# A change to a kernel

A Trainium2 kernel in raw Bass. Each change is traced through the code before it is run; then its result is given, and at the end why.

## The inputs

From the reference program:

~~~python
D_MODEL = 1024
BATCH = 1
SEQ = 1024
DEPTH = 2
GRID_W = 64
CTX_LEN = 256
ROPE_THETA = 10000.0
Q_BLOCK = 128
EPS = 1e-6
HALF_WIDTH = D_MODEL // 2
A_HEAD_DIM = 64
A_HEADS = HALF_WIDTH // A_HEAD_DIM
A_KV_HEADS = 2
A_WIDTH = A_HEADS * A_HEAD_DIM
A_KV_WIDTH = A_KV_HEADS * A_HEAD_DIM
B_HEAD_DIM = 128
B_HEADS = HALF_WIDTH // B_HEAD_DIM
B_WIDTH = B_HEADS * B_HEAD_DIM
B_CONV = 3
B_CHUNK = 128
IN_EVEN = A_WIDTH + 2 * A_KV_WIDTH + 4 * B_WIDTH + 4 * B_HEADS
MIX_EVEN = A_WIDTH + B_WIDTH
C_HEAD_DIM = 64
C_V_DIM = 2 * C_HEAD_DIM
C_HEADS = HALF_WIDTH // C_V_DIM
C_WIDTH = C_HEADS * C_V_DIM
D_HEADS = 4
D_Q_LORA = 256
D_KV_LORA = 128
D_NOPE = 64
D_ROPE = 32
D_V_DIM = HALF_WIDTH // D_HEADS
D_WIDTH = D_HEADS * D_V_DIM
IN_ODD = 3 * C_WIDTH + D_Q_LORA + D_KV_LORA + D_ROPE
MIX_ODD = C_WIDTH + D_WIDTH
N_EXPERTS = 32
N_GROUPS = 4
TOP_K = 2
D_EXPERT = 512
MOE_BLOCK = 128
kernel_name = "hybrid_gqa_mlstm_diffattn_mla_moe_prefix_dit"
~~~

The reference program's inputs, by name, type and shape:

~~~text
x: float32 [1, 1024, 1024]
c: float32 [1, 1024]
ctx: float32 [1, 256, 1024]
c_ctx: float32 [1024]
w_ada: float32 [2, 1024, 6144]
b_ada: float32 [2, 6144]
g_mix: float32 [2, 1024]
g_ffn: float32 [2, 1024]
e_w_in: float32 [1, 1024, 2832]
e_w_out: float32 [1, 1024, 1024]
e_g_q: float32 [1, 64]
e_g_k: float32 [1, 64]
e_conv_w: float32 [1, 3, 1024]
e_conv_b: float32 [1, 1024]
e_b_gates: float32 [1, 16]
e_g_h: float32 [1, 512]
o_w_in: float32 [1, 1024, 1952]
o_w_out: float32 [1, 1024, 1024]
o_g_qc: float32 [1, 64]
o_g_kc: float32 [1, 64]
o_lam: float32 [1, 4, 64]
o_g_sub: float32 [1, 128]
o_g_cq: float32 [1, 256]
o_w_uq: float32 [1, 256, 384]
o_g_ckv: float32 [1, 128]
o_w_ukv: float32 [1, 128, 768]
o_g_qd: float32 [1, 96]
o_g_kd: float32 [1, 96]
w_router: float32 [1024, 32]
b_router: float32 [32]
w1: float32 [2, 32, 1024, 512]
w3: float32 [2, 32, 1024, 512]
w2: float32 [2, 32, 512, 1024]
~~~

## The kernel

This version passes the check below. Parts that the changes do not touch are left out, as marked.

~~~python
import math
from contextlib import ExitStack
import numpy as np
import concourse.bass as bass
from concourse import mybir
F32 = mybir.dt.float32
I32 = mybir.dt.int32
U32 = mybir.dt.uint32
F32R = mybir.dt.float32r
ALU = mybir.AluOpType
ACT = mybir.ActivationFunctionType
AX = mybir.AxisListType
P = 128
D = 1024
KD = D // P
SEQ, CTX = 1024, 256
T = SEQ + CTX
NT, NTC = T // P, CTX // P
NTL = NT - NTC
PAIRS = NT // 2
GRID_W = 64
EPS = 1e-6
AH, AD, AKV = 8, 64, 2
BH, BD = 4, 128
AW, AKW, BW = AH * AD, AKV * AD, BH * BD
IN_EVEN = AW + 2 * AKW + 4 * BW + 4 * BH
CH, CD, CV = 4, 64, 128
# ... lines 28 to 32 left out
NE, NG, DE = 32, 4, 512
# ... lines 34 to 37 left out
AHEAD = 4
LISTW = MAXB + 2 * AHEAD
YB = -(-(MAXB + AHEAD - 1) * UNIT // P)
RING = 20
CHUNKS = 6
FIXED = 2
EARLY_SLOTS = 8
# ... lines 45 to 49 left out
class Count:
    def __init__(self, nc, name):
        self.sem, self.base, self.k = nc.alloc_semaphore(name), 0, 0
    def up(self, k=1):
        self.k += k
        return self.sem, k
    def now(self):
        return self.sem, self.base + self.k
    def but(self, n):
        return self.sem, self.base + self.k - n
    def turn(self, i, per):
        if i is None:
            return
        self.start = self.base + self.k if not hasattr(self, "start") or self.start is None else self.start
        self.base, self.k, self.per = self.start + i * per, 0, per
    def turned(self, turns):
        assert self.k == self.per, (self.k, self.per)
        self.base, self.k, self.start = self.start + turns * self.per, 0, None
# ... lines 68 to 93 left out
RSTD_1, RSTD_N = 6, 8
COLS_A = 96
COL_C, COL_CC, COL_GMIX, COL_GFFN, COL_CW, COL_CB = 0, 8, 16, 32, 48, 72
COLS_B = 80
V_SH1, V_SC1, V_G1, V_SH2, V_SC2, V_G2 = range(6)
NCHUNK = 2 * 6 * D // 512
EARLY = 2 * D // 512
LAST = range(NCHUNK - 8, NCHUNK)
# ... lines 102 to 114 left out
def ada_load(eng, A, q, dst, done):
    layer, col = q // (NCHUNK // 2), q % (NCHUNK // 2) * 512
# ... lines 117 to 126 left out
def modulation(nc, g, A, L):
    with nc.cleanup_on_exit():
        last = nc.alloc_sbuf_tensor("wa_last", [P, KD * 512], F32)
        zT, qT = (ap[:, :, :].rearrange("p a t -> p (a t)") for ap in (L.zT, L.qT))
# ... lines 131 to 133 left out
        th = nc.alloc_sbuf_tensor("th", [P, 2 * KD], F32)
# ... lines 135 to 141 left out
        turned, tanh_done, silu_done, picked = (nc.alloc_semaphore(n) for n in ("turned", "tanh_done", "silu_done", "picked"))
        x_sq = nc.alloc_semaphore("mod_x_sq")
        mod_mm, row_out, mod_turned = (nc.alloc_semaphore("mod_" + n) for n in ("mm", "row_out", "turned"))
        c = Count(nc, "dve_step")
        with nc.Block() as block:
# ... lines 147 to 160 left out
            def _(pe):
# ... lines 162 to 167 left out
                def turn(q):
                    pe.wait_ge(row_out, q + 1)
                    ada_turn(pe, L, ps_mt, 4 * q, mrow[:, q % 2, :], mod_turned)
# ... lines 171 to 199 left out
            def _(dve):
                dve.memset(L.cs[:, :, :], 0.0).then_inc(*c.up())
                dve.wait_ge(turned, 1)
# ... lines 203 to 205 left out
                dve.wait_ge(*c.now())
                dve.tensor_tensor(L.pick[:, :], L.pick[:, :], g.ident[:, 64:66], ALU.add).then_inc(*c.up())
                dve.wait_ge(*c.now())
                dve.tensor_tensor(L.pick[:, :], L.pick[:, :], g.ident[:, 96:98], ALU.add).then_inc(picked, 1)
                taps = lambda ap, a: ap.rearrange("p (w k) -> p w k", k=8)[:, :, a:a + 4]
                for a, scale in ((0, 0.5 * BD ** -0.5), (4, 0.5)):
                    dve.tensor_scalar(taps(L.halfw[:, :], a), taps(g.cols[:, COL_CW:COL_CW + 32], a), scale, None, ALU.mult).then_inc(*c.up())
                dve.wait_ge(tanh_done, 1)
                dve.scalar_tensor_tensor(out=th[:, :], in0=th[:, :], scalar=1.0, in1=g.cols[:, 0:2 * KD], op0=ALU.add, op1=ALU.mult).then_inc(*c.up())
                dve.wait_ge(*c.now())
                dve.tensor_scalar(L.cs[:, :, 0:2], th[:, :].rearrange("p (a k) -> p k a", a=2), 0.5, None, ALU.mult).then_inc(silu_done, 1)
                for h in range(2):
# ... lines 218 to 220 left out
                    dve.wait_ge(*c.now())
                    dve.tensor_scalar(L.x[:, h, :], L.x[:, h, :], L.xs[:, h, 2:3], None, ALU.mult).then_inc(*c.up())
                dve.wait_ge(mod_turned, EARLY)
                dve.tensor_tensor(g.mod[:, 0:4 * EARLY, :], ps_mt[:, 0:8 * EARLY].rearrange("p (a w) -> p a w", w=2),
                                  L.ba[:, 0:4 * EARLY].unsqueeze(2).to_broadcast([P, 4 * EARLY, 2]), ALU.add).then_inc(*c.up())
                dve.wait_ge(*c.now())
                ada_gain(dve, g, 0, 0).then_inc(*c.up())
def head_norm_rope(dve, c, g, S, n, hd, gain, rope, src, dst):
    x3 = src.rearrange("p (n d) -> p n d", n=n)
    sq3, nrm3 = S.sq[:, 0:n * hd].rearrange("p (n d) -> p n d", n=n), S.nrm[:, 0:n * hd].rearrange("p (n d) -> p n d", n=n)
    dve.wait_ge(*c.now())
    dve.tensor_tensor(sq3, x3, x3, ALU.mult).then_inc(*c.up())
    dve.wait_ge(*c.now())
    dve.tensor_reduce(S.ss[:, 0:n], sq3, AX.X, ALU.add).then_inc(*c.up())
    dve.wait_ge(*c.now())
    dve.tensor_scalar(S.ss[:, 0:n], S.ss[:, 0:n], 1.0 / hd, EPS, ALU.mult, ALU.add).then_inc(*c.up())
    rstd(dve, c, S.r[:, 0:n], S.ss[:, 0:n], S.s1[:, 0:n], S.s2[:, 0:n])
    dve.wait_ge(*c.now())
    dve.tensor_tensor(nrm3, x3, S.r[:, 0:n].unsqueeze(2).to_broadcast([P, n, hd]), ALU.mult).then_inc(*c.up())
    dve.wait_ge(*c.now())
    gained = nrm3 if rope else dst.rearrange("p (n d) -> p n d", n=n)
    dve.tensor_tensor(gained, nrm3, gain, ALU.mult).then_inc(*c.up())
HEAD_NORM_N = 3 + RSTD_N + 2
def rope_pairs(dve, c, S, x3, out3, cos, sin):
    a, b = S.ra[:, 0:x3.shape[1], 0:cos.shape[2]], S.rb[:, 0:x3.shape[1], 0:cos.shape[2]]
    for first, second, op, at in ((cos, sin, ALU.subtract, 0), (sin, cos, ALU.add, 1)):
        dve.wait_ge(*c.now())
        dve.tensor_tensor(a, x3[:, :, 0::2], first, ALU.mult).then_inc(*c.up())
        dve.tensor_tensor(b, x3[:, :, 1::2], second, ALU.mult).then_inc(*c.up())
        dve.wait_ge(*c.now())
        dve.tensor_tensor(out3[:, :, at::2], a, b, op).then_inc(*c.up())
ROPE_N = 6
# ... lines 253 to 264 left out
def place_of(i, h):
    final = isinstance(i, int) and i == PAIRS - 1
    first = isinstance(i, int) and i == 0 and h == 0
    return first, final, final and h == 1, (i, 0) if h else (i - 1, 1), (i + 1, 0) if h else (i, 1)
# ... lines 269 to 275 left out
def even_project(nc, g, A, L):
    QK = AW + AKW
    Z0, V0 = W_Z, W_V
    with nc.cleanup_on_exit():
        w, x = L.w, L.x
        hT = nc.alloc_sbuf_tensor("hT", [P, 2, KD, P], F32)
# ... lines 282 to 291 stand in the diff
        S.s1 = nc.alloc_sbuf_tensor("hn_s1", [P, 16], F32)
        S.s2 = nc.alloc_sbuf_tensor("hn_s2", [P, 16], F32)
        xs = L.xs
        gqk = nc.alloc_sbuf_tensor("gqk", [P, AH + AKV, AD], F32)
        ps_ab = nc.alloc_psum_tensor("ps_ab", [P, 2, 2, 512], F32)
        ps_r = nc.alloc_psum_tensor("ps_r", [P, 4, 512], F32)
        def s(name):
            return nc.alloc_semaphore("ep_" + name)
# ... lines 300 to 303 left out
        z_done, z_act, z_dve = s("z_done"), s("z_act"), s("z_dve")
# ... lines 305 to 307 left out
        slabs = L.zT[:, :, T - 512:T]
        acc, acc_pool = (L.qT[:, n, T - 512:T] for n in range(2))
        product = [L.qT[:, 2, T - 512:T], L.qT[:, 3, T - 512:T], L.kT[:, T - 512:T],
                   L.v[:, NT - 512 // AKW:NT, :].rearrange("p t n -> p (t n)")]
        slab_in = [s("slab_in0"), s("slab_in1")]
        used_dve = [s("used_dve0"), s("used_dve1")]
# ... lines 314 to 319 stand in the diff
            def _(sp):
                def x_load(n):
                    sp.wait_ge(t_done, 2 * n + 2)
                    sp.dma_start(x[:, n % 2, :], A["x"][0, n * P:(n + 1) * P, :]).then_inc(x_in[n % 2], 16)
                def slab_load(n, half):
# ... lines 325 to 329 left out
                    layer, col = (EARLY + n) // (NCHUNK // 2), (EARLY + n) % (NCHUNK // 2) * 512
                    sp.dma_start(slabs[:, 4 * half:4 * half + 4, :],
                                 A["w_ada"][layer, half * 512:(half + 1) * 512, col:col + 512].rearrange("(k p) n -> p k n", p=P)).then_inc(slab_in[half], 16)
# ... lines 333 to 353 left out
            def _(pool):
# ... lines 355 to 365 left out
                for part in range(4):
                    pool.dma_start(rows[:, :, part * 256:(part + 1) * 256],
                                   zeros[:, :].unsqueeze(1).to_broadcast([P, YB, 256])).then_inc(filled, 16)
                pool.wait_ge(filled, 64)
            @block.tensor
            def _(pe):
# ... lines 372 to 405 left out
                def turn_qk(i, h):
# ... lines 407 to 409 left out
                    to = h
                    if place_of(i, h)[2]:
                        to = 0
                        pe.wait_ge(qt_act, i * 2 + h)
                        pe.wait_ge(qt_dve, i * 2 + h)
                    else:
                        pe.wait_ge(z_act, i * 4 + 2 * h + 2)
                        pe.wait_ge(z_dve, i * 2 + h + 1)
                    for j in range(4):
                        pe.transpose(ps_ab[:, to, 0, j * P:(j + 1) * P], qkr[:, j * P:(j + 1) * P], g.ident)
                    pe.transpose(ps_ab[:, to, 1, 0:P], qkr[:, AW:AW + P], g.ident).then_inc(qt_done, 1)
                def tile(i, h):
                    first, final, last, before, after = place_of(i, h)
                    rows(i, h, (0, 1))
                    if not first:
                        turn_qk(*before)
                    rows(i, h, (2,))
                    if not last:
                        transposes(*after)
                    rows(i, h, (3,))
                    if last:
                        channels(i, h, (0,))
                        turn_qk(i, h)
                        channels(i, h, (1,))
                    else:
                        channels(i, h)
# ... lines 436 to 438 left out
            def _(act):
                act.sem_inc(r_act, 3)
                def squares(i, h):
                    act.wait_ge(x_in[h], i * 16 + 16)
                    if not isinstance(i, int) or i > 0:
                        act.wait_ge(z_dve, i * 2 + h - 1)
# ... lines 445 to 453 left out
                def rows_out(i, h):
                    act.wait_ge(r_done, i * 8 + 4 * h + 1)
                    act.wait_ge(qk_ready, i * 2 + h + 1)
                    act.copy(qk[:, 0:AW].rearrange("p (h k d) -> p k h d", k=AKV, d=AD),
                             ps_r[:, 0, :].rearrange("p (k h d) -> p k h d", k=AKV, d=AD)).then_inc(r_act, 1)
# ... lines 459 to 462 left out
                def gate_out(i, h):
                    act.wait_ge(r_done, i * 8 + 4 * h + 4)
                    act.activation(vo[:, BW:2 * BW], ps_r[:, 3, :], ACT.Tanh, scale=0.5).then_inc(r_act, 1)
                    act.wait_ge(r_act, i * 6 + 3 * h + 6)
                    act.dma_start(g.vo_dram[bass.ds(i * 256 + h * P, P), :], vo[:, :]).then_inc(vo_out, 16)
                def channels_out(i, h, halves=(0, 1)):
                    if is_tile(i, h, FREED):
                        for half in range(2):
                            act.wait_ge(used_dve[half], SUMMED)
                    for half in halves:
                        act.wait_ge(z_done, i * 4 + 2 * h + half + 1)
                        for cc in range(4 * half, 4 * half + 4):
                            m = act.activation(L.zT[:, cc, bass.ds(i * 256 + h * P, P)], ps_ab[:, h, half, (cc % 4) * P:(cc % 4) * P + P], ACT.Identity,
                                               scale=L.halfw[:, cc + 8:cc + 9], bias=L.halfw[:, cc + 24:cc + 25])
                        m.then_inc(z_act, 1)
                def q_out(i, h):
                    if is_tile(i, h, FREED):
                        act.wait_ge(dve_st, 16 * SUMMED)
                        act.wait_ge(pool_st, 16 * SUMMED)
# ... lines 482 to 487 stand in the diff
                        if half:
                            act.wait_ge(product_added, n * 7 + max(k - 4, 1))
                        elif not (isinstance(n, int) and n == 0):
                            act.wait_ge(product_added, n * 7 - 3 + k)
                        act.activation(product[k % 4], slabs[:, k, :], ACT.Copy, scale=L.cs[:, k, 1:2]).then_inc(product_made, 1)
                act.sem_inc(vo_out, 16)
                act.sem_inc(qk_ready, 1)
                def tile(i, h):
                    first, final, last, before, after = place_of(i, h)
                    sums, n = has_sums(i, h), i * 4 + 2 * h
                    if sums and not first:
                        weighed(n, 0)
                    rows_out(i, h)
                    if not first:
                        q_out(*before)
                    if sums and not first:
                        weighed(n, 1)
                    v_out(i, h)
                    if not last:
                        modulate(*after)
                    gate_out(i, h)
                    if sums:
                        for half in range(2):
                            weighed(n if first else n + 1, half)
                    if last:
                        channels_out(i, h, (0,))
                        q_out(i, h)
                        channels_out(i, h, (1,))
                    else:
                        channels_out(i, h)
                    if first:
                        for half in range(2):
# ... lines 520 to 533 stand in the diff
            @block.vector
            def _(dve):
                dve.sem_inc(r_dve, 1)
                def normalise(i, h):
# ... lines 538 to 540 left out
                    dve.wait_ge(*c.now())
# ... lines 542 to 548 left out
                def rows_out(i, h):
                    dve.wait_ge(r_done, i * 8 + 4 * h + 2)
                    if is_tile(i, h, FREED):
                        dve.wait_ge(product_added, 7 * SUMMED)
                    dve.tensor_copy(qk[:, AW:QK], ps_r[:, 1, 0:AKW]).then_inc(*c.up())
                    dve.tensor_copy(L.v[:, bass.ds(i * 2 + h, 1), :], ps_r[:, 1, AKW:2 * AKW].unsqueeze(1)).then_inc(*c.up())
# ... lines 555 to 560 stand in the diff
                    n3 = S.nrm[:, :].rearrange("p (n d) -> p n d", d=AD)
                    o3 = qkr[:, :].rearrange("p (n d) -> p n d", d=AD)
                    cos = g.rope[:, bass.ds(i * 2 + h, 1), 0:32].to_broadcast([P, AH + AKV, 32])
                    sin = g.rope[:, bass.ds(i * 2 + h, 1), 32:64].to_broadcast([P, AH + AKV, 32])
                    rope_pairs(dve, c, S, n3, o3, cos, sin)
                    dve.wait_ge(*c.now())
                    dve.sem_inc(qk_ready, 1)
                def channels_out(i, h, halves=(0, 1)):
                    at = i * 256 + h * P
                    for half in halves:
                        dve.wait_ge(z_act, i * 4 + 2 * h + half + 1)
                        edge = ps_ab[:, h, half, :].rearrange("p (a n) -> p a n", n=P)
                        for end, col in enumerate((0, P - 1)):
                            dve.tensor_copy(L.edges[:, end, 4 * half:4 * half + 4, bass.ds(i * 2 + h, 1)], edge[:, :, col:col + 1])
                        for cc in range(4 * half, 4 * half + 4):
                            z, raw = L.zT[:, cc, bass.ds(at + 1, P - 1)], ps_ab[:, h, half, (cc % 4) * P:(cc % 4) * P + P - 1]
                            m = dve.scalar_tensor_tensor(out=z, in0=raw, scalar=L.halfw[:, cc:cc + 1], in1=z, op0=ALU.mult, op1=ALU.add)
                        m.then_inc(*c.up())
                        dve.wait_ge(*c.now())
                        for cc in range(4 * half, 4 * half + 4):
                            z, raw = L.zT[:, cc, bass.ds(at, P - 1)], ps_ab[:, h, half, (cc % 4) * P + 1:(cc % 4) * P + P]
# ... lines 582 to 587 stand in the diff
                        if half == 0 and not (isinstance(n, int) and n == 0):
                            dve.wait_ge(dve_st, n * 16)
                        for k in range(4 * half, 4 * half + 4):
# ... lines 591 to 593 left out
                            else:
                                dve.wait_ge(*c.now())
                                m = dve.scalar_tensor_tensor(out=acc, in0=slabs[:, k, :], scalar=by, in1=acc, op0=ALU.mult, op1=ALU.add)
                            m.then_inc(*c.up())
                        dve.wait_ge(*c.now())
                        dve.sem_inc(used_dve[half], 1)
                def k_out(i, h):
                    dve.wait_ge(qt_done, i * 2 + h + 2)
                    dve.tensor_copy(L.kT[:, bass.ds(i * 256 + h * P, P)], ps_ab[:, 0 if place_of(i, h)[2] else h, 1, 0:P]).then_inc(qt_dve, 1)
# ... lines 603 to 610 stand in the diff
                    norm_rope(i, h)
                    if not last:
                        modulate(*after)
                    if sums:
                        summed(n if first else n + 1)
                    if last:
                        channels_out(i, h, (0,))
                        k_out(i, h)
                        channels_out(i, h, (1,))
                    else:
# ... lines 621 to 626 stand in the diff
                modulate(0, 0)
# ... lines 628 to 642 stand in the diff
    NC = 64
    def s(name):
        return nc.alloc_semaphore("ml_" + name)
    with nc.cleanup_on_exit():
# ... lines 647 to 649 left out
        cur = nc.alloc_sbuf_tensor("ml_cur", [P, 4, 4, BH], F32)
        m_row = nc.alloc_sbuf_tensor("ml_m_row", [1, 4, P], F32)
        m_col = nc.alloc_sbuf_tensor("ml_m_col", [P, 4], F32)
        halfw, edges = L.halfw, L.edges
        sel = nc.alloc_sbuf_tensor("ml_sel", [P, 2, 32], F32)
        arena = nc.alloc_sbuf_tensor("ml_arena", [P, 4 * T], F32)
        spare = nc.alloc_sbuf_tensor("ml_spare", [P, 4 * 2 * BH * P], F32)
        bc = [room[:, 2 * n * BH * P:2 * (n + 1) * BH * P].rearrange("p (n f) -> p n f", n=2) for room in (spare, arena) for n in range(2)]
        row_dram = nc.dram_tensor("ml_rows", (2, 2, NC, P), F32, kind="Internal").ap()
        staging = nc.alloc_sbuf_tensor("ml_staging", [P, 4, 4, BH, P], F32)
        qs, ks, qa, tm = (staging[:, :, n, :, :] for n in range(4))
        units = [(4 * n, 4 * n + 4) for n in range(SUMMED // 4)]
# ... lines 662 to 668 stand in the diff
        wa.append(arena[:, 0:KD * 512].rearrange("p (k n) -> p k n", n=512))
        assert LATE == len(wa)
        wt = nc.alloc_sbuf_tensor("ml_wt", [P, 2, BH, P], F32)
        mrow = wt[:, :, :, :].rearrange("p d h t -> p d (h t)")
        C = nc.alloc_sbuf_tensor("ml_C", [P, 2, BH, P + 4], F32)
        dn = nc.alloc_sbuf_tensor("ml_dn", [P, 3, BH], F32)
# ... lines 675 to 679 left out
        joined, t_out, z_out, sel_in, blank = s("joined"), s("t_out"), s("z_out"), s("sel_in"), s("blank")
# ... lines 681 to 696 left out
        def turns(eng, body):
# ... lines 698 to 705 left out
        with nc.Block() as block:
            @block.sync
            def _(sp):
# ... lines 709 to 714 left out
                def rows_in(b, step):
                    d, row = b % 2, step * 4 + 4 * (b // 2)
                    for n in range(2):
                        src = row_dram[n, d:d + 1, bass.ds(row, BH), :].rearrange("d r t -> d (r t)")
                        sp.dma_start(bc[b][:, n, :], src.to_broadcast([P, BH * P])).then_inc(loaded[b], 16)
# ... lines 720 to 738 left out
                turns(sp, body)
            @block.gpsimd
            def _(pool):
# ... lines 742 to 746 left out
                    pool.memset(sel[:, kind, kind:kind + 1], 1.0).then_inc(sel_in, 1)
                pool.memset(C[:, :, :, :], 0.0).then_inc(cleared, 1)
# ... lines 749 to 755 stand in the diff
                        for d in range(2):
                            b, tile = 2 * par + d, tiles(par)[d]
# ... lines 758 to 763 left out
                            pool.tensor_copy(cur[:, b, :, :], cols4[:, :, bass.ds(step * 4 + 4 * par + d * NC, BH)]).then_inc(staged, 1)
                            q = L.zT[:, 0:4, bass.ds(tile * P, P)]
                            pool.tensor_copy(qs[:, b, :, :], q).then_inc(staged, 1)
                            pool.tensor_copy(ks[:, b, :, :], L.zT[:, 4:8, bass.ds(tile * P, P)]).then_inc(staged, 1)
                            pool.tensor_tensor(tm[:, b, :, :], g.consts[:, (4 + d) * P:(5 + d) * P].unsqueeze(1).to_broadcast([P, BH, P]),
# ... lines 769 to 772 left out
            def _(pe):
# ... lines 774 to 782 left out
                def turn(n):
                    pe.wait_ge(ada_row, n + 1)
                    each = g.ident.rearrange("p (j w) -> p j w", w=32)[:, :, 0:2]
                    for m in range(4):
                        at = 32 * n + m * 8
                        mm = pe.matmul(ps_n[:, 0, at:at + 8], mrow[:, n % 2, m * P:(m + 1) * P], each, start=True, stop=True)
                    mm.then_inc(ada_turned, 1)
# ... lines 790 to 809 left out
                pe.matmul(ps_s[:, 1, 0:P], g.ident[:, 0:1].to_broadcast([P, P]), ai_col, start=True, stop=True).then_inc(gp, 1)
# ... lines 811 to 825 left out
                def body(it, step, tiles):
                    for b in range(4):
# ... lines 828 to 843 left out
                        for h in range(BH):
# ... lines 845 to 851 left out
            def _(act):
                act.sem_inc(w_ready, 4)
                act.sem_inc(kg_ready, 2)
                def ada_out(n):
                    act.wait_ge(ada_mm, n + 1)
                    if n >= 2:
# ... lines 858 to 866 stand in the diff
                act.activation(g_col, a_col, ACT.Ln, bias=g.ones[:, 0:1]).then_inc(gate_ln, 1)
                act.wait_ge(joined, 1)
                gate(0)
                gate(1)
                ada_out(0)
                act.wait_ge(gd, 6)
                act.activation(ai_row, mx_row, ACT.Exp, scale=-1.0, bias=m_col[:, 1:2]).then_inc(ga, 1)
                act.activation(g_row, a_row, ACT.Exp, bias=m_col[:, 2:3]).then_inc(ga, 1)
# ... lines 875 to 884 stand in the diff
                    for b in range(4):
                        d, u = b % 2, it * 4 + b
                        act.wait_ge(staged, u * 5 + 25)
                        act.wait_ge(sw_ready, u + 1)
                        for h in range(BH):
# ... lines 890 to 893 left out
                        for h in range(BH):
                            w = act.activation(kg[:, d, h, :], ps_k[:, 0, h * P:(h + 1) * P], ACT.Copy, scale=cur[:, b, 1, h:h + 1])
                        w.then_inc(kg_ready, 1)
                turns(act, body)
            @block.vector
            def _(dve):
                def own():
# ... lines 901 to 907 stand in the diff
                for dst, at in ((ig, 0), (dec, 4)):
                    v = [dst[:, d * NC:d * NC + 40].rearrange("p (s h) -> p s h", h=BH) for d in range(2)]
                    dve.tensor_copy(v[0], L.gates[:, :, at:at + 4]).then_inc(*c.up())
                    dve.tensor_copy(v[1][:, 0:2, :], L.gates[:, 1::-1, at + 8:at + 12]).then_inc(*c.up())
                    dve.tensor_copy(v[1][:, 2:10, :], L.gates[:, 9:1:-1, at + 8:at + 12]).then_inc(*c.up())
# ... lines 913 to 925 stand in the diff
                dve.scalar_tensor_tensor(out=lf, in0=dec, scalar=0.0, in1=g_col, op0=ALU.min, op1=ALU.subtract).then_inc(lf_ready, 1)
                dve.wait_ge(gp, 1)
# ... lines 928 to 937 left out
                last, top, m, tmp = (m_row[0:1, n, :].rearrange("o (d r) -> o d r", d=2) for n in range(4))
                for st in range(9):
                    a, b = slice(st * 4, st * 4 + 4), slice(st * 4 + 4, st * 4 + 8)
# ... lines 941 to 943 left out
                    dve.tensor_tensor(m[:, :, b], tmp[:, :, a], last[:, :, a], ALU.add).then_inc(*c.up())
# ... lines 945 to 956 left out
                gated(0)
# ... lines 958 to 962 left out
                gated(1)
                dve.wait_ge(gp, 7)
                dve.tensor_copy(dec[:, 0:NC], ps_s[:, 0, 0:NC]).then_inc(*c.up())
                dve.tensor_copy(dec[:, NC:P], ps_s[:, 1, NC:P]).then_inc(*c.up())
# ... lines 967 to 974 stand in the diff
                dve.sem_inc(c_out, 4)
                dve.wait_ge(ada_turned, LATE)
                for a, b in units:
                    to = slice(4 * (EARLY + a), 4 * (EARLY + b))
                    dve.tensor_tensor(g.mod[:, to, :].rearrange("p (j m) w -> p j m w", m=4), ps_n[:, 0, 8 * a:8 * b].rearrange("p (m j w) -> p j m w", m=4, w=2),
                                      L.ba[:, to].rearrange("p (j m) -> p j m", m=4).unsqueeze(3).to_broadcast([P, b - a, 4, 2]), ALU.add).then_inc(ada_done, 1)
# ... lines 981 to 1024 left out
def even_attend(nc, g, A, L):
    NJ = AH // AKV
# ... lines 1027 to 1059 left out
    def s(name):
        return nc.alloc_semaphore("ea_" + name)
    with nc.cleanup_on_exit():
# ... lines 1063 to 1068 left out
        rb = nc.alloc_sbuf_tensor("ea_rb", [P, 2, NJ * P], F32)
# ... lines 1070 to 1079 left out
        def turned(eng, group):
            who, value = turn_of[group]
            eng.wait_ge(t_act if who == "act" else t_dve, value)
# ... lines 1083 to 1085 left out
        with nc.Block() as block:
            @block.sync
            def _(sp):
# ... lines 1089 to 1091 left out
                for n, (j, k) in enumerate(slabs):
# ... lines 1093 to 1097 left out
                    layer, col = LAST[j] // (NCHUNK // 2), LAST[j] % (NCHUNK // 2) * 512
# ... lines 1099 to 1115 left out
            def _(pe):
# ... lines 1117 to 1126 left out
                def turn(n, i):
                    t, j = pairs[n]
                    group = group_of[n, i]
                    if i == 0:
                        pe.wait_ge(e_done, 2 * n + 2)
                    if group >= BANKS:
                        turned(pe, group - BANKS)
                    for m in range(4):
                        kt, kv = 2 * i + m // 2, m % 2
                        mm = pe.transpose(ps_t[:, group % BANKS, m * P:(m + 1) * P], sx[n % 3][:, kv, kt * P:(kt + 1) * P], g.ident)
                    mm.then_inc(t_done, 1)
# ... lines 1138 to 1276 left out
def mix_out(nc, g, A, layer, M, R):
    tag = f"mo{layer}_"
    HW = 512
    def s(name):
        return nc.alloc_semaphore(tag + name)
# ... lines 1282 to 1284 left out
    for _, kind in tiles:
# ... lines 1286 to 1289 left out
    with nc.cleanup_on_exit():
# ... lines 1291 to 1299 left out
        ss, rs, s1, s2 = (nc.alloc_sbuf_tensor(tag + n, [P, nh], F32) for n in ("ss", "rs", "s1", "s2"))
# ... lines 1301 to 1326 left out
        with nc.Block() as block:
# ... lines 1328 to 1361 left out
            def _(pool):
                def own():
                    pool.wait_ge(*pc.now())
                for n, (tile, kind) in enumerate(tiles):
# ... lines 1366 to 1371 left out
                    last = pool.tensor_tensor(r3, r3, M.gain, ALU.mult)
                    if M.gate is not None:
# ... lines 1374 to 1377 left out
                        last = pool.tensor_tensor(r, r, M.gate[:, n, :], ALU.mult)
# ... lines 1379 to 1521 left out
            def _(dve):
# ... lines 1523 to 1568 left out
                if M.late:
                    dve.wait_ge(ada_added, len(M.late) // 4)
                    scale, gain = 48 + V_SC2 * KD, COL_GFFN + KD
# ... lines 1572 to 1583 left out
    M.gate = L.qT[:, :, :].rearrange("p a t -> p (a t)").rearrange("p (n d) -> p n d", d=BW)
    M.gate_rows = g.vo_dram[:, BW:2 * BW].rearrange("(t p) n -> p t n", p=P)
    M.room = L.zT[:, 4:8, :].rearrange("p a t -> p (a t)")
    M.turned = lambda t, k: L.catT[:, k, t * P:(t + 1) * P]
# ... lines 1588 to 1601 left out
def odd_front(nc, g, A, L, R):
# ... lines 1603 to 1608 left out
    def s(name):
        return nc.alloc_semaphore("of_" + name)
    with nc.cleanup_on_exit():
# ... lines 1612 to 1618 left out
        ra = nc.alloc_sbuf_tensor("of_ra", [P, 2 * CH * 2, CD // 2], F32)
        rb = nc.alloc_sbuf_tensor("of_rb", [P, 2 * CH * 2, CD // 2], F32)
        zl = nc.alloc_sbuf_tensor("of_zl", [P, LZ + DR], F32)
        zj = g.bc["e_g_h"][:, 0:LZ]
        zT = nc.alloc_sbuf_tensor("of_zT", [P, 3, P], F32)
        qk2 = nc.alloc_sbuf_tensor("of_qk2", [P, 2 * DH, DK], F32)
        qkr2 = nc.alloc_sbuf_tensor("of_qkr2", [P, 2 * DH, P], F32)
# ... lines 1626 to 1644 left out
        with nc.Block() as block:
# ... lines 1646 to 1741 left out
                def up(n):
                    pe.wait_ge(zt_out, n + 1)
                    pe.wait_ge(out["l"], n + 1)
                    pe.wait_ge(out["k"], n + 1)
                    if n:
                        pe.wait_ge(lt_out, n)
                    else:
                        pe.wait_ge(up_in, 16)
                        pe.wait_ge(w_in["uq"], 16)
                    if lat(n):
                        for k in range(2):
                            pe.matmul(ps_r[:, bank["l"], 0:QW], zT[:, k, :], wuq[:, k, :], start=k == 0, stop=k == 1)
                    for half, ps in enumerate((ps_r[:, bank["k"], 0:KV], ps_x[:, 0, 0:KV])):
                        mm = pe.matmul(ps, zT[:, 2, :], wukv[:, half * KV:(half + 1) * KV], start=True, stop=True)
                    mm.then_inc(u_done, 1)
# ... lines 1757 to 1774 left out
            def _(act):
# ... lines 1776 to 1783 left out
                def modulate(n):
# ... lines 1785 to 1788 left out
                    for k in range(KD if n else KD // 2):
                        m = act.activation(hT[:, n % 2, k, :], ps_a[:, k // 4, (k % 4) * P:(k % 4 + 1) * P], ACT.Identity,
                                           scale=g.gain[:, 1, 0, k:k + 1, kind], bias=g.mod[:, 48 + V_SH1 * KD + k:48 + V_SH1 * KD + k + 1, kind])
# ... lines 1792 to 1887 left out
            def _(dve):
# ... lines 1889 to 1945 left out
                def heads_out(n):
# ... lines 1947 to 1953 left out
                    to = x3 if lat(n) else r3
# ... lines 1955 to 1961 left out
                def latent_heads_out(n):
# ... lines 1963 to 1967 left out
                    for gain, at in (("o_g_qd", 0), ("o_g_kd", DH)):
                        if at >= part.start:
                            gn = L.gain[gain].unsqueeze(1).to_broadcast([P, DH, DK])
                            dve.tensor_tensor(qkr2[:, at:at + DH, 0:DN], qk2[:, at:at + DH, 0:DN], gn[:, :, 0:DN], ALU.mult).then_inc(*c.up())
                            to = qk2 if lat(n) else qkr2
# ... lines 1973 to 2005 left out
def odd_attend(nc, g, A, L):
# ... lines 2007 to 2009 left out
    CHUNKS = [(a, min(a + 512, T)) for a in range(0, T, 512)]
    GROUPS = [range(a, min(a + 4, NT)) for a in range(0, NT, 4)]
    NC, NG_ = len(CHUNKS), len(GROUPS)
# ... lines 2013 to 2020 left out
    def s(name):
        return nc.alloc_semaphore("oa_" + name)
    with nc.cleanup_on_exit():
# ... lines 2024 to 2032 left out
        t_done, t_out, o_done, o_out = s("t_done"), s("t_out"), s("o_done"), s("o_out")
        vc_in, vd_in = s("vc_in"), s("vd_in")
        with nc.Block() as block:
# ... lines 2036 to 2042 left out
            def _(pe):
# ... lines 2044 to 2055 left out
                def turn(J, gi):
                    n, m = jobs[J]
                    group = NG_ * J + gi
                    if gi == 0:
                        if units[n][1] == "diff":
                            pe.wait_ge(mixed, mixes[n])
                        else:
                            pe.wait_ge(e_done, 2 * n + m + 1)
                    if group > 1:
                        pe.wait_ge(t_out, group - 1)
                    for at, kt in enumerate(GROUPS[gi]):
                        mm = pe.transpose(ps_t[:, group % 2, at * P:(at + 1) * P], sx[:, n % 3, m, kt * P:(kt + 1) * P], g.ident)
                    mm.then_inc(t_done, 1)
# ... lines 2069 to 2086 left out
                for n in range(N):
                    turns = [(J, gi) for J in jobs_in(n) for gi in range(NG_)]
# ... lines 2089 to 2101 left out
            def _(act):
# ... lines 2103 to 2114 left out
                for n in range(N):
                    turns = [(J, gi) for J in jobs_in(n) for gi in range(NG_)]
# ... lines 2117 to 2182 left out
    M.gate = None
    M.room = L.room[:, :]
    M.turned = None
# ... lines 2186 to 2188 left out
def route(nc, g, A, layer, R, nt, early, block):
# ... lines 2190 to 2193 left out
    def s(name):
        return nc.alloc_semaphore(tag + name)
# ... lines 2196 to 2205 left out
    spread, spread2, col = sb("spread", P), sb("spread2", P), sb("col", 16)
    rounds, first = sb("rounds", NE), sb("first", NE)
# ... lines 2208 to 2296 left out
        for part, last in ((slice(0, fixed), lead[:, :]), (slice(fixed, NE), number[:, fixed:NE]))[0 if fixed else 1:]:
# ... lines 2298 to 2382 left out
def experts(nc, g, A, layer, M, R, block):
    tag = f"ex{layer}_"
    def s(name):
        return nc.alloc_semaphore(tag + name)
# ... lines 2387 to 2390 left out
    th, hr, hT = R.work[:, 1536:1664], R.work[:, 1664:1792], R.work[:, 1792:1920]
# ... lines 2392 to 2408 left out
    def _(sp):
        for u in range(3, NE):
            e = expert_of(sp, R, u)
            for c in range(CHUNKS):
# ... lines 2413 to 2416 left out
                of, chunk = (q - RING) // CHUNKS, (q - RING) % CHUNKS
                if chunk == 0 or (of, chunk) == (0, 0):
                    start, more = span_of(sp, of)
                    last = start + more
# ... lines 2421 to 2473 left out
        def up(u, gb):
            pe.wait_ge(x_turned, gb + 2)
            pe.wait_ge(h_ready, gb + 1)
            for c in range(0, 4, 2):
                take(u, c)
                take(u, c + 1)
                at = (u * CHUNKS + c) % RING
                w = R.pair(at).rearrange("p a h n -> p a (h n)")
                for kk in range(4):
                    for n in range(QU):
                        rows, k = slice(n * UNIT, (n + 1) * UNIT), 2 * c + kk
                        mm = pe.matmul(ps_h[rows, :], xT[:, k * UNIT:(k + 1) * UNIT], w[:, :, kk * DE + n * P:kk * DE + (n + 1) * P], start=k == 0, stop=k == KD - 1)
                        if kk % 2 == 0 and n == 0:
                            mm.then_inc(w_used, 1)
            mm.then_inc(up_done, 1)
# ... lines 2489 to 2519 left out
    def _(act):
# ... lines 2521 to 2523 left out
        def gate(gb):
            act.wait_ge(up_done, gb + 1)
            act.wait_ge(th_used, gb + 1)
            act.activation(th, ps_h[:, 0:P], ACT.Tanh, scale=0.5).then_inc(th_done, 1)
# ... lines 2528 to 2538 left out
        for now in range(1, AHEAD):
            gate(now)
            store(now, now - 1, 0)
        with act.Fori(1, inside(total // AHEAD, 2, MAXB // AHEAD) + 1) as i:
            for j in range(AHEAD):
                now = i * AHEAD + j
# ... lines 2545 to 2577 left out
def combine(nc, g, A, M, R, block):
    def s(name):
        return nc.alloc_semaphore("cb_" + name)
# ... lines 2581 to 2586 left out
    row_mm, row_out, gated, summed, y_scaled, y_added = (s(n) for n in ("row_mm", "row_out", "gated", "summed", "y_scaled", "y_added"))
# ... lines 2588 to 2648 left out
def ffn(nc, g, A, layer, M, R, nt, upto):
    with nc.cleanup_on_exit():
        with nc.cleanup_on_exit():
            R.list = nc.alloc_sbuf_tensor(f"list{layer}", [P, LISTW], I32)
            R.table = nc.alloc_sbuf_tensor(f"table{layer}", [P, NE + 1], I32)
            R.perm = nc.alloc_sbuf_tensor(f"perm{layer}", [P, NE], I32)
            R.ring = nc.alloc_sbuf_tensor(f"w_ring{layer}", [P, RING - EARLY_SLOTS, 2, 1024], F32)
            ring = [R.ring[:, q, :, :] for q in range(RING - EARLY_SLOTS)]
            R.slots = R.early + ring if layer else ring + R.early
            R.work = nc.alloc_sbuf_tensor(f"work{layer}", [P, WORK], F32)
            held, room, other = (EARLY_SLOTS, R.early_room, R.ring) if layer else (RING - EARLY_SLOTS, R.ring, R.early_room)
# ... lines 2660 to 2672 left out
def build(nc, A, out, upto=99, only=None):
# ... lines 2674 to 2679 left out
    g.mod = nc.alloc_sbuf_tensor("mod", [P, 96, 2], F32)
    g.gain = nc.alloc_sbuf_tensor("gain", [P, 2, 2, KD, 2], F32)
# ... lines 2682 to 2695 left out
    R.gate = nc.alloc_sbuf_tensor("gate", [P, NT, 2], F32)
# ... lines 2697 to 2699 left out
        L = Shared()
        L.qT = nc.alloc_sbuf_tensor("qT", [P, 4, T], F32)
        L.kT = nc.alloc_sbuf_tensor("kT", [P, T], F32)
        L.v = nc.alloc_sbuf_tensor("v", [P, NT, AKW], F32)
        L.gates = nc.alloc_sbuf_tensor("gates", [P, NT, 4 * BH], F32)
        L.zT = nc.alloc_sbuf_tensor("zT", [P, 8, T], F32)
        L.cs, L.ba, L.pick = g.cs, g.ba, g.pick
        L.halfw = nc.alloc_sbuf_tensor("halfw", [P, 32], F32)
        L.edges = nc.alloc_sbuf_tensor("edges", [P, 2, 8, NT], F32)
# ... lines 2709 to 2719 left out
        L.hb = nc.alloc_sbuf_tensor("hb", [P, NT, BW], F32)
# ... lines 2721 to 2724 left out
        L.catT = L.zT[:, 0:4, :]
# ... lines 2726 to 2744 left out
        L = Shared()
        L.place = early[:, :, :, :].rearrange("p a h n -> p (a h n)")
        L.go = nc.alloc_sbuf_tensor("go", [P, GO_N], F32)
        L.gain = {n: L.go[:, GO[n][0]:GO[n][0] + GO[n][1]] for n in GO}
        L.neg_lam = nc.alloc_sbuf_tensor("neg_lam", [P, 1], F32)
        cat = nc.alloc_sbuf_tensor("cat1", [P, NTL * D], F32)
        L.cat = cat[:, :].rearrange("p (t d) -> p t d", d=D)
        L.scratch = cat[:, :]
# ... lines 2753 to 2768 left out
        L.room = nc.alloc_sbuf_tensor("room", [P, 4 * D], F32)
# ... lines 2770 to 2773 left out
    R.final = lambda t: out[0, t * P:(t + 1) * P, :]
# ... lines 2775 to 2792 left out
    turned = list(range(FIXED)) + [r for r in spread if r >= FIXED]
# ... lines 2794 to 2824 left out
~~~

## The check

Each version is built for the chip and then run in the instruction-level simulator with its race detector on. The run must end, and the outputs must be finite and agree with the reference within bounds. A version can fail by a data race, a semaphore race, a deadlock, NaN or inf, wrong values, a read of memory that it has not written, or a refusal by the build. The simulator fills memory that was never written with NaN and refuses most reads of bytes that still belong to an earlier tile. The race detector takes semaphore waits and drains, with what follows from them, as order. Queue order serves between TensorE's matmuls and transposes, except in the row-tile case below; on another engine it does not order a compute instruction's write after an earlier compute instruction's read, whatever the distance. It also counts as data races, when nothing orders them, two engines on one PSUM bank and 32-partition quadrant, reads included; two matmuls from different row tiles of one tiling mode into one bank and quadrant; and two Pool instructions in which different Q7 cores both read or both write the same 16 partitions, the cores being counted from each operand's start partition. A wait on an engine's compute instruction covers its earlier compute instructions. Most reads of SBUF or PSUM bytes last written under another tensor's name are refused, padding included.

## Change 1, to the kernel above

~~~diff
--- before.py
+++ after.py
@@ -282,10 +282,11 @@
         S = Shared()
         qk = nc.alloc_sbuf_tensor("qk", [P, QK], F32)
         S.sq = nc.alloc_sbuf_tensor("sq", [P, QK], F32)
-        S.nrm = nc.alloc_sbuf_tensor("nrm", [P, QK], F32)
+        turning = nc.alloc_sbuf_tensor("turning", [P, 2 * QK], F32)
+        S.nrm = turning[:, 0:QK]
         qkr = S.sq
-        S.ra = nc.alloc_sbuf_tensor("ra", [P, AH + AKV, AD // 2], F32)
-        S.rb = nc.alloc_sbuf_tensor("rb", [P, AH + AKV, AD // 2], F32)
+        S.ra, S.rb = (turning[:, QK + n * QK // 2:QK + (n + 1) * QK // 2].rearrange("p (n d) -> p n d", d=AD // 2) for n in range(2))
+        th = turning[:, 0:8 * P].rearrange("p (a n) -> p a n", n=P)
         vo = nc.alloc_sbuf_tensor("vo", [P, 2 * BW], F32)
         S.ss = nc.alloc_sbuf_tensor("hn_ss", [P, 16], F32)
         S.r = nc.alloc_sbuf_tensor("hn_r", [P, 16], F32)
@@ -314,6 +315,7 @@
         product_made, product_added = s("product_made"), s("product_added")
         dve_st, pool_st = s("dve_st"), s("pool_st")
         FREED = SUMMED // 2
+        settled, squashed, gated = s("settled"), s("squashed"), s("gated")
         c = Count(nc, "ep_dve_step")
         with nc.Block() as block:
             @block.sync
@@ -482,6 +484,12 @@
                     act.wait_ge(qt_done, i * 2 + h + 2)
                     act.copy(L.qT[:, :, bass.ds(i * 256 + h * P, P)],
                              ps_ab[:, 0 if place_of(i, h)[2] else h, 0, :].rearrange("p (a n) -> p a n", n=P)).then_inc(qt_act, 1)
+                def squash(t):
+                    act.wait_ge(z_dve, t + 2)
+                    act.wait_ge(settled, 2 * (t + 1 if t + 1 < NTC else t))
+                    for a, b, scale in ((0, 4, BD ** 0.5), (4, 8, 1.0)):
+                        m = act.activation(th[:, a:b, :], L.zT[:, a:b, t * P:(t + 1) * P], ACT.Tanh, scale=scale)
+                    m.then_inc(squashed, 1)
                 def weighed(n, half):
                     act.wait_ge(slab_in[half], n * 16 + 16)
                     for k in range(4 * half, 4 * half + 4):
@@ -520,14 +528,11 @@
                             weighed(1, half)
                     if not final:
                         squares(i + 1, h)
+                    if not first and not final:
+                        squash(i * 2 + h - 1)
                 act.sem_inc(x_sq, 2)
                 modulate(0, 0)
-                tile(0, 0)
-                tile(0, 1)
-                with act.Fori(0, FREED // 2 - 1) as j:
-                    tile(j + 1, 0)
-                    tile(j + 1, 1)
-                for i in range(FREED // 2, PAIRS):
+                for i in range(PAIRS):
                     tile(i, 0)
                     tile(i, 1)
                 act.wait_ge(vo_out, 16 * NT + 16)
@@ -555,6 +560,8 @@
                     dve.tensor_tensor(L.gates[:, bass.ds(i * 2 + h, 1), :], ps_r[:, 1, 2 * AKW:2 * AKW + 4 * BH].unsqueeze(1),
                                       g.bc["e_b_gates"].unsqueeze(1), ALU.add).then_inc(r_dve, 1)
                 def norm_rope(i, h):
+                    if i > 0:
+                        dve.wait_ge(gated, i * 2 + h - 1)
                     dve.wait_ge(r_act, i * 6 + 3 * h + 4)
                     dve.wait_ge(qt_done, i * 2 + h + 1)
                     head_norm_rope(dve, c, g, S, AH + AKV, AD, gqk[:, :, :], True, qk[:, :], None)
@@ -582,6 +589,19 @@
                             m = dve.scalar_tensor_tensor(out=z, in0=raw, scalar=L.halfw[:, cc + 16:cc + 17], in1=z, op0=ALU.mult, op1=ALU.add)
                     if halves[-1]:
                         m.then_inc(z_dve, 1)
+                def settle(t):
+                    dve.wait_ge(z_dve, t + 1)
+                    sides = ((0, L.edges[:, 0, :, t:t + 1], L.zT[:, :, t * P - 1:t * P]), (1, L.edges[:, 1, :, t - 1:t], L.zT[:, :, t * P:t * P + 1]))
+                    for end, edge, _ in sides:
+                        tap = (16, 0)[end]
+                        dve.tensor_tensor(edge, edge, L.halfw[:, tap:tap + 8].unsqueeze(2), ALU.mult).then_inc(*c.up())
+                    dve.wait_ge(*c.now())
+                    for _, edge, z in sides:
+                        dve.tensor_tensor(z, z, edge, ALU.add).then_inc(settled, 1)
+                def gate(t):
+                    dve.wait_ge(squashed, t + 1)
+                    z = L.zT[:, :, t * P:(t + 1) * P]
+                    dve.scalar_tensor_tensor(out=z, in0=th, scalar=1.0, in1=z, op0=ALU.add, op1=ALU.mult).then_inc(gated, 1)
                 def summed(n):
                     for half in range(2):
                         dve.wait_ge(slab_in[half], n * 16 + 16)
@@ -603,8 +623,11 @@
                 def tile(i, h):
                     first, final, last, before, after = place_of(i, h)
                     sums, n = has_sums(i, h), i * 4 + 2 * h
+                    t = i * 2 + h
                     if sums and not first:
                         summed(n)
+                    if t > 1:
+                        gate(t - 2)
                     rows_out(i, h)
                     if not first:
                         k_out(*before)
@@ -621,6 +644,8 @@
                         channels_out(i, h)
                     if first:
                         summed(1)
+                    if t not in (0, NTC, NT - 1):
+                        settle(t)
                     if not final:
                         normalise(i + 1, h)
                 dve.sem_inc(xh_ready, 2)
@@ -628,15 +653,7 @@
                 dve.wait_ge(L.rest_in, 16 * (1 + len(g.broadcasts)))
                 dve.tensor_copy(gqk[:, 0:AH, :], g.bc["e_g_q"].unsqueeze(1).to_broadcast([P, AH, AD])).then_inc(*c.up())
                 dve.tensor_copy(gqk[:, AH:, :], g.bc["e_g_k"].unsqueeze(1).to_broadcast([P, AKV, AD])).then_inc(*c.up())
-                tile(0, 0)
-                tile(0, 1)
-                turns = FREED // 2 - 1
-                with dve.Fori(0, turns) as j:
-                    c.turn(j, 2 * (1 + RSTD_1) + 2 * (2 + HEAD_NORM_N + ROPE_N) + 2 * (2 * KD + 2))
-                    tile(j + 1, 0)
-                    tile(j + 1, 1)
-                c.turned(turns)
-                for i in range(turns + 1, PAIRS):
+                for i in range(PAIRS):
                     tile(i, 0)
                     tile(i, 1)
 def even_mlstm(nc, g, A, L):
@@ -662,7 +679,7 @@
         LATE = len(units)
         VV, HW = 4 * BH * (P + 4), 2 * BH * P
         third = nc.alloc_sbuf_tensor("ml_third", [P, VV + 2 * HW], F32)
-        tb = [third[:, VV:VV + T], spare[:, 2 * 2 * BH * P:2 * 2 * BH * P + T]]
+        tb = [room.rearrange("p (a n) -> p a n", n=2 * P) for room in (third[:, VV:VV + 8 * P], spare[:, 2 * 2 * BH * P:2 * 2 * BH * P + 8 * P])]
         vv = third[:, 0:VV].rearrange("p (b h e) -> p b h e", b=4, h=BH)
         sw, kg = (third[:, VV + n * HW:VV + (n + 1) * HW].rearrange("p (d h t) -> p d h t", d=2, h=BH) for n in range(2))
         wa = [staging[:, 2 * n:2 * n + 2, :, :, :].rearrange("p a b h t -> p (a b h t)").rearrange("p (k n) -> p k n", n=512) for n in range(2)]
@@ -749,7 +766,7 @@
                 pool.memset(L.hb[:, :, :], 0.0).then_inc(cleared, 1)
                 pool.wait_ge(cleared, 2)
                 pool.sem_inc(staged, 20)
-                pool.wait_ge(z_out, 8)
+                pool.wait_ge(z_out, 2)
                 pool.wait_ge(tabs_ready, 1)
                 def body(it, step, tiles):
                     for par in range(2):
@@ -858,9 +875,7 @@
                         act.wait_ge(ada_turned, n - 1)
                     act.copy(mrow[:, n % 2, :], ps_c[:, n % 2, :]).then_inc(ada_row, 1)
                 def gate(cc):
-                    if cc > 1:
-                        act.wait_ge(z_out, cc - 1)
-                    act.activation(tb[cc % 2], L.zT[:, cc, :], ACT.Tanh, scale=BD ** 0.5 if cc < 4 else 1.0).then_inc(t_out, 1)
+                    act.activation(tb[cc], L.zT[:, 4 * cc:4 * cc + 4, T - 2 * P:T], ACT.Tanh, scale=(BD ** 0.5, 1.0)[cc]).then_inc(t_out, 1)
                 act.wait_ge(gate_abs, 1)
                 act.activation(a_col, bcum, ACT.Exp, scale=-1.0).then_inc(gate_exp, 1)
                 act.wait_ge(gate_exp, 1)
@@ -875,10 +890,7 @@
                 ada_out(1)
                 act.wait_ge(gd, 7)
                 act.activation(em_col, em_col, ACT.Exp, scale=-1.0).then_inc(ga, 1)
-                gate(2)
                 ada_out(2)
-                for cc in range(3, 8):
-                    gate(cc)
                 act.wait_ge(tabs_ready, 1)
                 act.wait_ge(ada_turned, LATE)
                 def body(it, step, tiles):
@@ -901,7 +913,8 @@
                     dve.wait_ge(*c.now())
                 def gated(cc):
                     dve.wait_ge(t_out, cc + 1)
-                    dve.scalar_tensor_tensor(out=L.zT[:, cc, :], in0=tb[cc % 2], scalar=1.0, in1=L.zT[:, cc, :], op0=ALU.add, op1=ALU.mult).then_inc(z_out, 1)
+                    z = L.zT[:, 4 * cc:4 * cc + 4, T - 2 * P:T]
+                    dve.scalar_tensor_tensor(out=z, in0=tb[cc], scalar=1.0, in1=z, op0=ALU.add, op1=ALU.mult).then_inc(z_out, 1)
                 for dst in (ig, dec):
                     dve.memset(dst, 0.0).then_inc(*c.up())
                 own()
@@ -913,13 +926,13 @@
                 own()
                 dve.wait_ge(blank, 2)
                 dve.scalar_tensor_tensor(out=bcum, in0=dec, scalar=-1.0, in1=dec, op0=ALU.mult, op1=ALU.max).then_inc(gate_abs, 1)
-                for end, tap in ((0, 16), (1, 0)):
-                    dve.tensor_tensor(edges[:, end, :, :], edges[:, end, :, :], halfw[:, tap:tap + 8].unsqueeze(2).to_broadcast([P, 8, NT]), ALU.mult).then_inc(*c.up())
+                t = NT - 1
+                sides = ((16, edges[:, 0, :, t:t + 1], L.zT[:, :, t * P - 1:t * P]), (0, edges[:, 1, :, t - 1:t], L.zT[:, :, t * P:t * P + 1]))
+                for tap, edge, _ in sides:
+                    dve.tensor_tensor(edge, edge, halfw[:, tap:tap + 8].unsqueeze(2), ALU.mult).then_inc(*c.up())
                 own()
-                z4 = L.zT[:, :, :].rearrange("p a (t n) -> p a t n", n=P)
-                for a, b in ((0, NTC), (NTC, NT)):
-                    for end, to, of, col in ((0, slice(a, b - 1), slice(a + 1, b), P - 1), (1, slice(a + 1, b), slice(a, b - 1), 0)):
-                        dve.tensor_tensor(z4[:, :, to, col], z4[:, :, to, col], edges[:, end, :, of], ALU.add).then_inc(*c.up())
+                for _, edge, z in sides:
+                    dve.tensor_tensor(z, z, edge, ALU.add).then_inc(*c.up())
                 own()
                 dve.sem_inc(joined, 1)
                 dve.wait_ge(gate_ln, 1)
@@ -967,8 +980,6 @@
                 own()
                 dve.wait_ge(ga, 3)
                 dve.sem_inc(tabs_ready, 1)
-                for cc in range(2, 8):
-                    gated(cc)
                 dve.sem_inc(sw_ready, 2)
                 dve.sem_inc(n_done, 2)
                 dve.sem_inc(h_out, 2)
~~~

### Trace

1. Hunks in order.
- 282: `turning` [P, 2*QK] holds S.nrm, S.ra, S.rb and a new view `th`.
- 314: semaphores `settled`, `squashed`, `gated`.
- 482: ACT `squash(t)` reads L.zT and writes th.
- 520: the ACT tile calls squash under a condition; the Fori becomes a Python loop.
- 555: norm_rope waits on `gated`.
- 582: DVE `settle(t)` and `gate(t)`.
- 603 and 621: the DVE tile calls them.
- 628: the DVE Fori and c.turn/c.turned are gone.
- 662: mLSTM `tb` becomes two [P, 8, 256] rooms.
- 749: the pool waits z_out 2 instead of 8.
- 858, 875: ACT gate handles tiles 8 and 9 only, in two calls.
- 901, 913: DVE gated and the last edge join match that.
- 967: the later gated calls go.

2. Sizes: QK = AW + AKW = 512 + 128 = 640. `turning` has 1280 columns: nrm 0:640, ra 640:960, rb 960:1280. ra and rb become [P, 10, 32], as before. th is 0:1024, so it overlaps nrm, ra and 64 columns of rb. Tiles: T = 1280, NT = 10, NTC = 2, PAIRS = 5. Write u = 2i+h, so u runs 0..9.

3. Can squash overwrite nrm/ra/rb while DVE still reads them? At ACT tile u it runs squash(u-1), whose first line is `act.wait_ge(z_dve, t + 2)`, that is z_dve >= u+1. That increment is the last of DVE channels_out(u), which follows norm_rope(u) on the same engine, and norm_rope's last op is waited on before `qk_ready` rises. The next norm_rope, u+1, is held by `dve.wait_ge(gated, i * 2 + h - 1)`: for u = 2 it needs 1, for u = 5 it needs 4. DVE tile u runs gate(u-2) earlier, making the count u-1. th is therefore read before it is overwritten. For u = 1 no wait exists, yet squash(0) starts only after z_dve reaches 2, which follows norm_rope(1).

4. Do the settled values mean what squash assumes? settle runs for u in 1, 3, 4, 5, 6, 7, 8, each adding 2. squash(0) waits 2*1 = 2: settle(1). squash(1) waits 2: tile 1 is the end of the context and needs no later neighbour. squash(2) waits 4: settle(1) and settle(3), right. squash(6) waits 12: settles 1, 3, 4, 5, 6, 7, right. Edge 0 of tile t and edge 1 of tile t-1 were copied in channels_out before z_dve reached t+1, and `dve.wait_ge(z_dve, t + 1)` opens settle. The product-to-add order is held by `dve.wait_ge(*c.now())`.

5. Does gate(t) race with settle? gate(t) waits squashed >= t+1, and squash(t) itself waited for the settle that finishes tile t. The zT columns of tile t are then written only by gate(t), except that settle(t+1) touched its last column earlier, covered by the same chain. Slabs share tiles 6..9, but the FREED waits in channels_out precede those tiles' writes.

6. Do the counts of `squashed` meet the waits of `gate`? DVE side, tile body:
`if t > 1:` / `gate(t - 2)`, with t = 2..9, so gate(0) to gate(7). The waits are `squashed >= t + 1`, that is 1, 2, ..., 8.
ACT side:
`if not first and not final:` / `squash(i * 2 + h - 1)`.
From place_of, `final = isinstance(i, int) and i == PAIRS - 1`, which is true for i = 4 with either h. The third item returned, `final and h == 1`, is the one named `last`.

7. ACT trips by hand.
- u = 0: first, no squash.
- u = 1: squash(0), squashed becomes 1.
- u = 2: squash(1), 2.
- u = 4: squash(3), 4.
- u = 7 (i = 3, h = 1): squash(6), 7.
- u = 8 (i = 4, h = 0): final is True, no squash.
- u = 9: final, no squash.
The total is 7. The name `squashed` is new and its only increment is `m.then_inc(squashed, 1)` in squash, called only here; nothing seeds it.

8. DVE trips near the end. At t = 8, gate(6) waits 7, which ACT tile 7 supplies. At t = 9, gate(7) waits squashed >= 8, and the semaphore stays at 7. It comes before rows_out(4, 1), so DVE never copies its share of that tile, never raises qk_ready for it, and never runs k_out or channels_out for tile 9. Could ACT reach a squash later? After `for i in range(PAIRS)` it goes on to waits on vo_out and what follows, and in tile 9 its rows_out waits `qk_ready` >= 10, which only DVE's norm_rope(4, 1) can give. ACT and PE stall behind it.

9. Is an earlier stop possible? At u = 2, gate(0) needs ACT to finish tile 1, whose squash(0) needs settle(1) in DVE tile 1, already past. The same one-tile lag holds through u = 8, so no cycle forms before. The removed c.turn leaves `base` at 0 with `k` counting on, and `c.now()` stays consistent in an unrolled loop.

10. mLSTM remainder, briefly. `tb` takes 8*P = 1024 columns in place of 1280. gate(0) and gate(1) cover channels 0:4 and 4:8 of tiles 8 and 9 in L.zT[T-256:T]; z_out totals 2, matching the pool's wait. The join there handles only t = 9, the one settle skips. Tile 7 is outside that range, so it was meant to be gated by gate(7) in even_project, which agrees that squash(7) is owed at u = 8.

11. Weighing: the buffer sharing and the settle counts hold. The single fault is the count of squash calls, 7 against a wait for 8, and it holds on every schedule. The forecast is that the Vector engine stays for ever at gate(7) in the last tile of even_project, a hang.

Verdict before the run: it deadlocks (chance of passing: 3 in 100).

### Result

The version deadlocked.

~~~text
DeadlockException: Deadlock detected!
simulate(): machine quiescent with 15 timeline(s) still parked — deadlock:
  The program has branches, so an instruction said to be still to come may never run.
  Core 0: DVE is stuck at I-3154 (TensorScalarPtr, kernel.py:604): ep_squashed (Sem133) is 7 and must be >= 8. Everything 
~~~

## Trying a fix

Steps 6 to 8 found this fault: `ep_squashed` is 7 against the 8 that `gate(7)` needs. The guard `not final` also drops ACT tile (4, 0), which owes `squash(7)`. A repair must supply that call and omit only tile (4, 1), hence `last`.

~~~diff
--- before.py
+++ after.py
@@ -529,5 +529,5 @@
                     if not final:
                         squares(i + 1, h)
-                    if not first and not final:
+                    if not first and not last:
                         squash(i * 2 + h - 1)
                 act.sem_inc(x_sq, 2)
~~~

ACT now squashes tiles 0 to 7, so `squashed` reaches 8. The new call waits for `z_dve` at 9 and `settled` at 14, both supplied by DVE tile 8 before gate(7). Those waits also protect `th`, and norm_rope(4, 1) waits for `gated` at 8. No new cycle appears. The remaining risk is a fault in the mLSTM part, which the hang hid; its printed counts and room sizes agree, so a pass is likely. Chance of passing: 88 in 100.

The patched version passed the check.

The run confirms that eight squashes meet the eight gates and that nothing behind them, mLSTM included, fails in the simulator; the patched version was not run on a chip. The patch cures the fault: tile 7 gets its gate. The try says that the repair must omit only tile (4, 1); the guard also omits tile (0, 0), through `not first`, as before. It gives up no part of the change. It adds one call, with its waits, to ACT tile (4, 0).

## Why change 1 failed

No schedule raises a semaphore whose increments are all used up, so a wait above their total can never end; the rule follows from the code. Before the change, `t_out` paired eight `gate` calls in ACT with eight `gated` calls in DVE, both unguarded. A chip would hang too: the Trainium skill's page on debugging hangs names unsatisfiable semaphore waits as a cause (not run).

The trace in hindsight. The forecast was right. Steps 6 to 8 decided it by setting seven squashes against eight gates.

Step 8 says of qk_ready >= 10 "which only DVE's norm_rope(4, 1) can give". False: `act.sem_inc(qk_ready, 1)` seeds 1, and nine tiles bring it to 10, so norm_rope(4, 0) gives it. ACT stops at a later place.

Step 1 says "two [P, 8, 256] rooms". False: 8 * 128 = 1024 columns in rows of 256 make [P, 4, 256].

Step 10 calls t = 9 "the one settle skips". False: `if t not in (0, NTC, NT - 1):` skips 0, 2 and 9.

Step 5 leaned on the left-out `is_tile` and SUMMED. The patched version settles the doubts on buffer sharing for the simulator.

To carry over. When a change adds a producer on one engine and a consumer on another, each under its own loop guard, count both over all trips, the last ones included, and compare the total of increments with the largest value waited for.
